# A change to a kernel

A Trainium2 kernel in raw Bass. Each change is traced through the code before it is run; then its result is given, and at the end why.

## The inputs

From the reference program:

~~~python
D_MODEL = 1024
BATCH = 1
SEQ = 1024
DEPTH = 1
NORM_EPS = 1e-6
RWKV_HEAD = 64
RWKV_HEADS = 8
RWKV_DIM = RWKV_HEADS * RWKV_HEAD
DECAY_LORA = 64
ICLR_LORA = 64
GATE_LORA = 160
GN_EPS = 64e-5
MLA_HEADS = 8
Q_LORA = 256
KV_LORA = 128
NOPE_DIM = 64
ROPE_DIM = 32
V_DIM = 64
ROPE_THETA = 10000.0
Q_BLOCK = 128
D_FF = 4 * D_MODEL
RWKV_SIZES = (RWKV_DIM, RWKV_DIM, RWKV_DIM, DECAY_LORA, ICLR_LORA, GATE_LORA)
RWKV_COLS = 3 * RWKV_DIM + DECAY_LORA + ICLR_LORA + GATE_LORA
IN_SIZES = (RWKV_COLS, Q_LORA, KV_LORA, ROPE_DIM, D_MODEL, D_MODEL)
IN_COLS = RWKV_COLS + Q_LORA + KV_LORA + ROPE_DIM + 2 * D_MODEL
kernel_name = 'hybrid_rwkv7_mla_gated_block'
_drawn_inputs = setup_inputs
def setup_inputs(seed: int = 0) -> dict:
    key = jax.random.key(seed)
    ks = jax.random.split(key, 32)
    f32 = jnp.float32
    L = DEPTH
    def nrm(k, shape, scale):
        return jax.random.normal(k, shape, f32) * scale
    def gain(k, shape):
        return 1.0 + 0.05 * jax.random.normal(k, shape, f32)
    return {
        'x': jax.random.normal(ks[0], (BATCH, SEQ, D_MODEL), f32),
        'positions': jnp.broadcast_to(jnp.arange(SEQ, dtype=jnp.int32)[None, :], (BATCH, SEQ)),
        'norm_mix': gain(ks[1], (L, D_MODEL)),
        'w_in': nrm(ks[2], (L, D_MODEL, IN_COLS), D_MODEL ** -0.5),
        'mu_shift': jax.random.uniform(ks[3], (L, RWKV_COLS), f32, 0.0, 1.0),
        'w0': jax.random.uniform(ks[4], (L, RWKV_DIM), f32, -6.0, 1.0),
        'w_up': nrm(ks[5], (L, DECAY_LORA, RWKV_DIM), 0.5 * DECAY_LORA ** -0.5),
        'a0': nrm(ks[6], (L, RWKV_DIM), 0.5),
        'a_up': nrm(ks[7], (L, ICLR_LORA, RWKV_DIM), 0.5 * ICLR_LORA ** -0.5),
        'g_up': nrm(ks[8], (L, GATE_LORA, RWKV_DIM), GATE_LORA ** -0.5),
        'k_k': 0.85 + 0.05 * jax.random.normal(ks[9], (L, RWKV_DIM), f32),
        'k_a': gain(ks[10], (L, RWKV_DIM)),
        'r_k': nrm(ks[11], (L, RWKV_HEADS, RWKV_HEAD), 0.1),
        'ln_w': gain(ks[12], (L, RWKV_DIM)),
        'ln_b': nrm(ks[13], (L, RWKV_DIM), 0.02),
        'w_o_rwkv': nrm(ks[14], (L, RWKV_DIM, D_MODEL), RWKV_DIM ** -0.5),
        'q_norm': gain(ks[15], (L, Q_LORA)),
        'w_uq': nrm(ks[16], (L, Q_LORA, MLA_HEADS * (NOPE_DIM + ROPE_DIM)), Q_LORA ** -0.5),
        'kv_norm': gain(ks[17], (L, KV_LORA)),
        'w_ukv': nrm(ks[18], (L, KV_LORA, MLA_HEADS * (NOPE_DIM + V_DIM)), KV_LORA ** -0.5),
        'w_o_mla': nrm(ks[19], (L, MLA_HEADS * V_DIM, D_MODEL), (MLA_HEADS * V_DIM) ** -0.5),
        'w_out': nrm(ks[20], (L, D_MODEL, D_MODEL), D_MODEL ** -0.5),
        'norm_ffn': gain(ks[21], (L, D_MODEL)),
        'w_ff_up': nrm(ks[22], (L, D_MODEL, D_FF), D_MODEL ** -0.5),
        'w_ff_down': nrm(ks[23], (L, D_FF, D_MODEL), D_FF ** -0.5),
        'norm_final': gain(ks[24], (D_MODEL,)),
    }
def setup_inputs(seed=0):
    import zlib
    import numpy as np
    out = dict(_drawn_inputs(seed))
    spreads = {}
    factors = {'w_up': 7.22,
     'k_k': 29.616,
     'k_a': 3.076,
     'ln_w': 17.054,
     'ln_b': 40.959,
     'q_norm': 8.0,
     'kv_norm': 8.0,
     'norm_ffn': 3.563,
     'r_k': 3.512}
    for name, (base, spread) in spreads.items():
        noise = np.random.default_rng([zlib.crc32(name.encode()), seed]).standard_normal(out[name].shape)
        drawn = base * np.exp(spread * noise) if base else spread * noise
        out[name] = jnp.asarray(drawn.astype(out[name].dtype))
    for name, factor in factors.items():
        out[name] = (out[name] * factor).astype(out[name].dtype)
    return out
~~~

## The kernel

This version passes the check below. Parts that the changes do not touch are left out, as marked.

~~~python
import numpy as np
import concourse.bass as bass
from concourse import mybir
from contextlib import ExitStack
F32, F32R, I32 = mybir.dt.float32, mybir.dt.float32r, mybir.dt.int32
ALU = mybir.AluOpType
ACT = mybir.ActivationFunctionType
AXX = mybir.AxisListType.X
P = 128
T, D, FF = 1024, 1024, 4096
NT, KD, NF = T // P, D // P, FF // P
HALF = 512
NH = 8
RH = 64
RD = NH * RH
RC = RD // P
# ... lines 17 to 23 left out
CH = 64
NC = T // CH
BL = 32
# ... lines 27 to 65 left out
BANKS = (2, 6, 7, 4, 5, 3, 0, 1)
def evacuated_act(n):
    return sum(kind in "qk" or kind == "v" and j % 2 == 0 for kind, _, j in OUTS[:n + 1])
# ... lines 69 to 74 stand in the diff
def halves(u):
    return 1 if u // NH < 4 else 2
# ... lines 77 to 84 left out
        self.sem, self.base, self.n = sem, 0, 0
# ... lines 86 to 90 left out
        self.outer, self.per = self.base + self.n, per
# ... lines 92 to 97 left out
        self.sem, self.start = sem, start
# ... lines 99 to 127 left out
NS = NG // 2
ND = len(DOWN) * NS
def down_loads(s):
    return sum(1 + sum(at is not None for at in DOWN[t // NS][1:3]) for t in range(s % 2, s + 1, 2))
# ... lines 132 to 137 left out
def program(nc, a, out):
    ctx = ExitStack()
    top = {}
    def place(at_kb, *tensors):
        with ExitStack() as here:
            if at_kb:
                here.enter_context(nc.sbuf_tensor(f"gap{len(top)}", [P, int(at_kb * KB)], F32))
            got = [here.enter_context(nc.sbuf_tensor(n, s, t)) for n, s, t in tensors]
        used = at_kb + sum(int(np.prod(s[1:])) for _, s, _ in tensors) / KB
        top[tensors[0][0]] = used
        assert used <= 207, (tensors[0][0], used)
        return got
    def sem(name):
        return ctx.enter_context(nc.semaphore(name))
    with ctx:
        (ident, vcol, vrow, bones, small, cneg, cmask, cosv, sinv, kr, rope_t,
         lam, sbon, psums, bsel) = place(
# ... lines 155 to 158 left out
            ("lam", [P, RC, NC], F32), ("sbon", [P, NT, RC, 2], F32), ("psums", [P, 2, NT * NH], F32),
# ... lines 160 to 192 left out
        zdif, zw, iclr, kk, rn, cum, einv, edec, ar, zk, bT = place(
            107.25, ("zdif", [P, T], F32), ("zw", [P, T], F32), ("iclr", [P, T], F32), ("kk", [P, T], F32),
            ("rn", [P, T], F32), ("cum", [P, T], F32), ("einv", [P, T], F32), ("edec", [P, NC, CH + 1], F32),
            ("ar", [P, RC, 2, T], F32), ("zk", [P, RC, T], F32), ("bT", [P, RC, T], F32))
        wau = cmask[:].rearrange("p a b -> p (a b)")
        lcs = rope_t[:].rearrange("p a h j -> p (a h j)")
        lst, = place(203.3125, ("lst", [P, NT * 2 * BL], F32))
# ... lines 200 to 210 stand in the diff
        assert top["mq_even"] <= 91 and top["tt"] <= 139.3125 and top["zdif"] == 203.3125
        mq = (mq_even, mq_odd)
# ... lines 213 to 255 left out
        for w, at in (("A11", 179), ("A22", 183), ("A12", 59), ("S3", 63), ("S2", 67), ("S1", 187), ("S4", 191)):
            split[w] = place(at, (f"{w}_hi", [P, 4, P], F32R), (f"{w}_lo", [P, 4, P], F32R))
        c1, = place(71, ("c1", [P, 2, HALF], F32))
# ... lines 259 to 275 left out
        z_raw = [place(at, (f"z_raw{n}", [P, 2, HALF], F32))[0] for n, at in enumerate((107, 111, 119, 123))]
# ... lines 277 to 290 left out
        ps = [ctx.enter_context(nc.psum_tensor(f"bank{i}", [P, 512], F32)) for i in range(8)]
# ... lines 292 to 324 left out
        s_rs = sem("q_rope_summed")
# ... lines 326 to 386 left out
        s_iba = sem("inverse_blocks_evacuated_act")
        s_ibd = sem("inverse_blocks_evacuated_dve")
        s_wm = sem("mv_product")
        s_we = sem("mv_evacuated")
        s_twm = sem("solved_mv_product")
# ... lines 392 to 398 stand in the diff
        s_st = sem("state_ready")
        s_ym = sem("y_product")
        s_yc = sem("y_centered")
# ... lines 402 to 409 left out
        s_yt = sem("yT_evacuated")
# ... lines 411 to 451 left out
        dch, ach, pch = Chain(sem("dve_chain")), Chain(sem("act_chain")), Chain(sem("pool_chain"))
# ... lines 453 to 458 left out
        def uq_parts(dst, src):
# ... lines 460 to 463 left out
            return [(rope[:, :, 0], by_group[:, :, :, NOPE:QH]),
# ... lines 465 to 472 stand in the diff
            return slice(CH * (m ^ h), CH * (m ^ h) + CH)
        def by_pair(x):
            return x.rearrange("p (q h v) -> p q h v", h=2, v=RH)
# ... lines 476 to 481 left out
        with nc.Block() as block:
            @block.sync
            def _(sp):
# ... lines 485 to 489 left out
                for name, rows, w in VROWS[4:]:
                    r0 = VAT[name]
                    src = a["r_k"][0].rearrange("(r q) k -> r (q k)", r=rows) if name == "r_k" else a[name][0].rearrange("(r w) -> r w", w=P)
                    sp.dma_start(vrow[r0:r0 + rows, 0:w], src).then_inc(s_vec, 16)
# ... lines 494 to 503 left out
                def store_chunk(w):
# ... lines 505 to 508 left out
                    elif n == NRC - 2:
# ... lines 510 to 512 left out
                    elif n == NRC - 1:
# ... lines 514 to 517 left out
                    elif 2 * RC <= n < 3 * RC:
# ... lines 519 to 530 left out
                sp.dma_start(kT[NOPE:QH, 1:NH, :], kT[NOPE:QH, 0:1, :].to_broadcast([ROPE, NH - 1, T])).then_inc(s_rd, 16)
                sp.wait_ge(s_eg, 16)
                for k in range(4):
                    g, j = k // 2, k % 2
                    sp.wait_ge(s_rs, k + 1)
# ... lines 536 to 601 left out
                sp.wait_ge(s_pj, 2 * NW)
                sp.wait_ge(s_ibm, 2 * RC)
# ... lines 604 to 610 stand in the diff
                def load_wo(n, b):
                    for w in range(2):
# ... lines 613 to 616 left out
                sp.wait_ge(s_iba, 2 * RC)
                sp.wait_ge(s_ibd, 2 * RC)
# ... lines 619 to 625 stand in the diff
                for h in range(2):
                    sp.wait_ge(s_m[h], 2 * NT)
# ... lines 628 to 630 left out
                sp.wait_ge(s_ym, NT - 2)
# ... lines 632 to 636 left out
                sp.wait_ge(s_ym, NT)
# ... lines 638 to 752 left out
            def _(pool):
                pch(pool, nc.gpsimd.memset(small[:, 250:251], NORM_EPS))
                pch(pool, nc.gpsimd.memset(ident[:], 0.0))
# ... lines 756 to 760 left out
                pch(pool, nc.gpsimd.memset(cneg[:], 0.0))
                nc.gpsimd.affine_select(out=cneg[:], in_=cneg[:], compare_op=ALU.is_ge, fill=NEG, base=0,
                                        pattern=[[-1, P]], channel_multiplier=1).then_inc(s_cst2, 1)
                def rotate(x1, x2, o1, o2, cos, sin, t):
# ... lines 765 to 767 left out
                    pch(pool, nc.gpsimd.tensor_tensor(t[3], x1, sin, ALU.mult))
# ... lines 769 to 772 left out
                nc.gpsimd.tensor_scalar(cosn[:], cosv[:].unsqueeze(2).to_broadcast([P, NT, NH, 16]), 1.0, 0.0, ALU.mult, ALU.add)
                for w, sign in enumerate((-1.0, 1.0)):
                    ins = nc.gpsimd.tensor_scalar(sinn[:, :, :, w, :], sinv[:].unsqueeze(2).to_broadcast([P, NT, NH // 2, 16]),
# ... lines 776 to 782 left out
                for k in range(4):
# ... lines 784 to 787 left out
                    nc.gpsimd.tensor_tensor(qr[:, j, :], rp_cos[:], rp_sin[:], ALU.add).then_inc(s_rs, 1)
# ... lines 789 to 803 left out
                pch(pool, nc.gpsimd.memset(cmask[:, 1, :], 1.0))
                for w, base in ((0, -1), (1, 0)):
                    pch(pool, nc.gpsimd.affine_select(out=cmask[:, 1, w * P:(w + 1) * P], in_=cmask[:, 1, w * P:(w + 1) * P],
                                                      compare_op=ALU.is_ge, fill=0.0, base=base, pattern=[[1, P]],
                                                      channel_multiplier=-1))
                for r in (0, CH):
                    for w, kind in enumerate((1, 0, 1)):
                        ins = nc.gpsimd.tensor_scalar(cm3[r:r + CH, w * CH:(w + 1) * CH], cmask[r:r + CH, 1, kind * P + r:kind * P + r + CH],
                                                      1.0, 0.0, ALU.mult, ALU.add)
                        if (r, w) != (CH, 2):
                            pch(pool, ins)
# ... lines 815 to 817 left out
                pch(pool, nc.gpsimd.memset(xs[:], 0.0))
                nc.gpsimd.memset(xs[:].rearrange("p b s t -> p b (s t)")[:, :, 0:BL * BL:BL + 1], 1.0).then_inc(s_x0, 1)
                pool.wait_ge(s_x0, 1)
                pool.wait_ge(s_xst, 32)
                nc.gpsimd.memset(tt[:], 0.0).then_inc(s_z0z, 1)
# ... lines 823 to 829 stand in the diff
                pool.wait_ge(s_ls, 48 * RC)
# ... lines 831 to 847 stand in the diff
                        for h in range(2):
                            v0 = slice(h * RH, (h + 1) * RH)
                            ins = nc.gpsimd.tensor_scalar(bonus(i)[:, c * P + h * RH:c * P + (h + 1) * RH], nat[:, i % 3, c, 3, v0],
# ... lines 851 to 853 left out
                    nc.gpsimd.tensor_tensor(bonus(i), bonus(i), lnb[:], ALU.add).then_inc(s_bv, 1)
                    pool.wait_ge(s_bv, i + 1)
                def finish_y(i):
                    y = yc[:, i % 3, :]
                    pool.wait_ge(s_yn, i + 1)
                    pch(pool, nc.gpsimd.tensor_tensor(y, y, lnw[:], ALU.mult))
                    nc.gpsimd.tensor_tensor(y, y, bonus(i), ALU.add).then_inc(s_pn, 1)
                    pool.wait_ge(s_pn, i + 1)
# ... lines 862 to 868 stand in the diff
                            pool.wait_ge(s_m[h], 2 * NT)
                        make_bonus(NT - 2)
                    if i >= 2:
# ... lines 872 to 879 stand in the diff
                    nc.gpsimd.tensor_tensor(b11r[:, :, sl], t2r[:, :, sl], b11r[:, :, sl], ALU.subtract).then_inc(s_tp.sem, 1)
# ... lines 881 to 889 left out
            def _(act):
# ... lines 891 to 910 left out
                for name, rows, w in VROWS[:4]:
                    r0 = VAT[name]
                    if name == "mu_tail":
                        for q in range(TAIL_STORES):
                            act.dma_start(vrow[r0:r0 + rows, q * w:(q + 1) * w],
                                          a["mu_shift"][0:1, RWKV_COLS - w:RWKV_COLS]).then_inc(s_vec, 16)
                        continue
                    src = a["mu_shift"][0, 0:rows * P] if name == "mu" else a[name][0]
                    act.dma_start(vrow[r0:r0 + rows, 0:w], src.rearrange("(r w) -> r w", w=P)).then_inc(s_vec, 16)
# ... lines 920 to 1002 left out
                def evac_fill(n, g, bank, func):
                    act.wait_ge(s_cp, NT + 3 + 2 * n + g)
                    act.wait_ge(s_wcl, KD + 2 + n)
                    nc.scalar.activation(fz[:, g * HALF:(g + 1) * HALF], ps[bank][:], func).then_inc(s_ce, 1)
# ... lines 1007 to 1110 left out
                def inverse_first(c):
                    act.wait_ge(s_ibm, c + 1)
                    nc.scalar.activation(xg[0:BL, 16 * c:16 * c + 16, :], ps[4 + c][0:BL, :].rearrange("p (n t) -> p n t", t=BL),
                                         ACT.Copy).then_inc(s_iba, 1)
                def inverse_second(c):
                    act.wait_ge(s_ibm, RC + c + 1)
                    nc.scalar.activation(tt[0:BL, 16 * c:16 * c + 16, BL:CH], ps[4 + c][0:BL, :].rearrange("p (n t) -> p n t", t=BL),
                                         ACT.Copy).then_inc(s_iba, 1)
# ... lines 1119 to 1146 left out
                def nat_evac(i, c):
                    act.wait_ge(s_tn, RC * i + c + 1)
                    if i >= 3:
                        act.wait_ge(s_ym, i - 2)
                        act.wait_ge(s_nv, i - 2)
                    nc.scalar.activation(nat[:, i % 3, c], ps[0][:].rearrange("p (w v) -> p w v", v=P), ACT.Copy).then_inc(s_nat, 1)
                def w_evac(i, hs):
                    n = 2 * i + hs
                    act.wait_ge(s_wm, n + 1)
                    to = by_pair(wv[:, n % 2, :])
                    src = [ps[3 + h][:, 0:P].rearrange("p (q v) -> p q v", v=RH) for h in range(2)]
                    nc.scalar.activation(to[:, :, 0], src[0], ACT.Copy)
                    for m in range(2):
                        ins = nc.scalar.activation(to[turned(0, m), :, 1], src[1][turned(1, m)], ACT.Copy)
                    ins.then_inc(s_we, 1)
                def tw_evac(i, hs):
                    n = 2 * i + hs
                    act.wait_ge(s_twm, n + 1)
                    if i >= 2:
                        act.wait_ge(s_us, 2 * (i - 1))
                    for h in range(2):
                        ins = nc.scalar.activation(by_pair(taw[:, i % 2, hs * 256:(hs + 1) * 256])[:, :, h],
                                                   ps[3 + h][:, P:2 * P].rearrange("p (q v) -> p q v", v=RH), ACT.Copy)
                    ins.then_inc(s_tw, 1)
                def tat_evac(i, hs):
                    act.wait_ge(s_tam, 2 * i + hs + 1)
                    if i >= 2:
                        act.wait_ge(s_us, 2 * (i - 1))
                    for m in range(2):
                        nc.scalar.activation(tat[:, i % 2, m, 2 * hs:2 * hs + 2], ps[1 + m][:, 384:512].rearrange("p (c t) -> p c t", t=CH),
                                             ACT.Copy).then_inc(s_tat, 1)
                def square_y(i):
                    act.wait_ge(s_yc, i + 1)
                    if i:
                        act.wait_ge(s_ysr, i)
                    nc.scalar.activation(ysq[:], yc[:, i % 3, :], ACT.Square).then_inc(s_ysq, 1)
# ... lines 1183 to 1185 left out
                def evac_y(i):
                    act.wait_ge(s_ytm, i + 1)
                    nc.scalar.activation(vT[:, i, :, :], ps[yT_bank(i)][:].rearrange("p (c t) -> p c t", t=P), ACT.Copy).then_inc(s_yt, 1)
# ... lines 1189 to 1195 stand in the diff
                        act.wait_ge(s_gup, 64)
                        nc.scalar.activation(gupt_hi[TW:2 * TW, :], gupt_in[TW:2 * TW, :], ACT.Copy).then_inc(s_zh, 1)
                    elif n == 1:
                        nc.scalar.activation(gup0_hi[:], gup0[:, 0:RD - P], ACT.Copy)
                        nc.scalar.activation(gup0_last[:], gup0[:, RD - P:RD], ACT.Copy).then_inc(s_zh, 1)
# ... lines 1201 to 1210 stand in the diff
                        o_high(0)
                        o_high(1)
# ... lines 1213 to 1217 left out
                    if j < NT:
                        nat_evac(j, 2)
# ... lines 1220 to 1225 left out
                        root_y(i - 2)
                    if j < NT:
# ... lines 1228 to 1233 stand in the diff
                def g_evac(n):
                    act.wait_ge(s_gm, n + 1)
# ... lines 1236 to 1370 left out
                def copy_c1(g):
# ... lines 1372 to 1374 left out
                    nc.scalar.activation(c1[:, g % 2, :], ps[g % 2][:], ACT.Copy).then_inc(s_c1, 1)
# ... lines 1376 to 1489 left out
            def _(dve):
# ... lines 1491 to 1609 left out
                for n, (kind, g, j) in enumerate(OUTS):
                    sl, bank = slice(g * HALF, (g + 1) * HALF), ps[BANKS[n % 8]]
# ... lines 1612 to 1614 left out
                    if kind == "x":
                        if 2 * g + j:
                            dve.wait_ge(s_rs, 2 * g + j)
                        nc.vector.tensor_tensor(rp_cos[:], bank[:], cosT[:, sl], ALU.mult).then_inc(s_qd, 1)
                    elif kind == "rot":
                        nc.vector.tensor_tensor(rp_sin[:], bank[:], sinT[:, sl], ALU.mult).then_inc(s_qd, 1)
                    elif kind == "v":
                        nc.vector.tensor_copy(vm[:, j, :], bank[:]).then_inc(s_qd, 1)
                    else:
                        nc.vector.tensor_copy((qT if kind == "q" else kT)[0:NOPE, 2 * j + 1, sl], bank[NOPE:P, :]).then_inc(s_qd, 1)
# ... lines 1625 to 1685 left out
                def shift(w):
                    n, slot = WINDOWS[w][1], w % 2
                    to = (ar[:, n, 1, :] if n < RC else zk[:, n - RC, :] if n < 2 * RC else zw[:] if n == 3 * RC else zdif[:])
# ... lines 1689 to 1727 left out
                def scale_ab(c):
# ... lines 1729 to 1736 left out
                    nc.vector.scalar_tensor_tensor(kk[:], ar[:, c, 1, :], col("r_k", c), zk[:, c, :], ALU.mult, ALU.mult).then_inc(s_rk, 1)
# ... lines 1738 to 1762 left out
                def inverse_first(c):
                    dve.wait_ge(s_ibm, c + 1)
                    nc.vector.tensor_copy(xg[CH:CH + BL, 16 * c:16 * c + 16, :],
                                          ps[4 + c][CH:CH + BL, :].rearrange("p (n t) -> p n t", t=BL)).then_inc(s_ibd, 1)
                def inverse_second(c):
                    dve.wait_ge(s_ibm, RC + c + 1)
                    nc.vector.tensor_copy(tt[CH:CH + BL, 16 * c:16 * c + 16, BL:CH],
                                          ps[4 + c][CH:CH + BL, :].rearrange("p (n t) -> p n t", t=BL)).then_inc(s_ibd, 1)
                def invert(r0, r1):
# ... lines 1772 to 1774 left out
                    for r in range(r0, r1):
                        cols, rows = r + 1, BL - 1 - r
                        shape = [P, 2, cols, rows]
                        prod = xprod[:, :, 0:cols * rows].rearrange("p b (s t) -> p b s t", t=rows)
                        later = xs[:, :, 0:cols, r + 1:BL]
                        dch(dve, nc.vector.tensor_tensor(prod, lp[:, :, r + 1:BL, r].unsqueeze(2).to_broadcast(shape),
                                                         xs[:, :, 0:cols, r:r + 1].to_broadcast(shape), ALU.mult))
# ... lines 1782 to 1834 left out
                def mask(i, hs):
                    for h in range(2):
                        dve.wait_ge(s_pr[h], 2 * i + hs + 1)
                        if i >= 3:
                            dve.wait_ge(s_ym, i - 2)
                        nc.vector.tensor_tensor(mq[h][:, i % 3, 2 * hs:2 * hs + 2].rearrange("p c w t -> p c (w t)"),
                                                ps[1 + h][:, 0:384].rearrange("p (c q) -> p c q", c=2),
                                                cm3.unsqueeze(1).to_broadcast([P, 2, 3 * CH]), ALU.mult).then_inc(s_m[h], 1)
                def u_add(n):
# ... lines 1844 to 1846 left out
                    if i >= 2:
                        dve.wait_ge(s_ym, i - 1)
                    for h in range(2):
                        ins = nc.vector.tensor_tensor(by_pair(usb[:, i % 2, :])[r:r + CH, :, h], ps[5 + h][r:r + CH, 0:256].rearrange("p (c v) -> p c v", v=RH),
                                                      by_pair(taw[:, i % 2, :])[turned(h, n % 2), :, h], ALU.add)
                    ins.then_inc(s_us, 1)
# ... lines 1853 to 1872 stand in the diff
                    dve.wait_ge(s_ysr, i + 1)
                    nc.vector.tensor_scalar(small[:, 40:48], small[:, 56:64], 1.0 / RH, GN_EPS, ALU.mult, ALU.add).then_inc(s_yv, 1)
                def y_scale(i):
                    dve.wait_ge(s_yr, i + 1)
                    inv_root(small[:, 64:72], small[:, 48:56], small[:, 40:48], small[:, 72:80])
                    y = yc[:, i % 3, :].rearrange("p (h v) -> p h v", v=RH)
                    nc.vector.tensor_tensor(y, y, small[:, 64:72].unsqueeze(2).to_broadcast([P, NH, RH]), ALU.mult).then_inc(s_yn, 1)
                def finish_y(i):
# ... lines 1881 to 1883 left out
                    dch(dve, nc.vector.tensor_tensor(yc[:, i % 3, :], yc[:, i % 3, :], lnw[:], ALU.mult))
                    nc.vector.tensor_tensor(yc[:, i % 3, :], yc[:, i % 3, :], bonus_last[:, i - (NT - 2), :], ALU.add).then_inc(s_pn, 1)
# ... lines 1886 to 1930 left out
                def y_gated(g, c):
                    dve.wait_ge(s_ge, RC * g + c + 1)
                    dve.wait_ge(s_yt, NT // 2 * (g + 1))
# ... lines 1934 to 2051 left out
                def sums_low(dst, raw, at):
                    for k in range(4):
                        dve.wait_ge(*s_hTh(at + k + 1))
# ... lines 2055 to 2062 left out
                def weight_sum(w, g):
                    ua, ub = up_a[g % 2], up_b[g % 2]
                    at = ("S1", "S2", "S3", "S4").index(w)
# ... lines 2066 to 2080 left out
                def block11(g):
# ... lines 2082 to 2086 left out
                    nc.vector.tensor_tensor(f11[:, g % 2, :], c1[:, g % 2, :], ps[(4, 5)[g] if g < 2 else 7][:], ALU.add).then_inc(s_add, 1)
                def v_sum(g):
# ... lines 2089 to 2094 left out
                    nc.vector.tensor_tensor(vsum[:], c1[:, g % 2, :], ps[2][:], ALU.add).then_inc(s_add, 1)
# ... lines 2096 to 2276 left out
            def _(pe):
# ... lines 2278 to 2292 left out
                def project_c(i, k0=0, k1=KD):
                    if i >= 2 and k0 == 0:
                        pe.wait_ge(s_ce, i - 1)
                    tok = slice(i * P, (i + 1) * P)
# ... lines 2297 to 2339 left out
                def project(n):
                    kind, g, j = OUTS[n]
                    bank = ps[BANKS[n % 8]]
# ... lines 2343 to 2350 left out
                    if kind == "v":
                        tok = slice(j * P, (j + 1) * P)
# ... lines 2353 to 2429 left out
                def fill(bank, g, j0, j1):
                    for j in range(j0, j1):
                        k = j // 3
                        st, mv = ((fw_hi, uT[0]), (fw_lo, uT[0]), (fw_hi, uT[1]))[j % 3]
# ... lines 2434 to 2525 left out
                def l_products(c):
# ... lines 2527 to 2529 left out
                    for i in range(NT):
                        for h, m in ((0, 0), (1, 1), (0, 1), (1, 0)):
                            rows, tok = slice(64 * h, 64 * h + 64), slice(i * P + CH * m, i * P + CH * m + CH)
# ... lines 2533 to 2536 left out
                def inverse_first():
                    pe.wait_ge(s_zz, 16 * 8)
                    pe.wait_ge(*s_bn(1))
                    for n in range(NT * NH):
                        for m in range(2):
                            rows = slice(CH * m, CH * m + CH)
# ... lines 2543 to 2546 left out
                def inverse_second():
                    for n in range(NT * NH):
                        if n % 16 == 0:
                            pe.wait_ge(s_iba, n // 16 + 1)
                            pe.wait_ge(s_ibd, n // 16 + 1)
                        for m in range(2):
                            rows = slice(CH * m, CH * m + CH)
# ... lines 2554 to 2578 left out
                def naturals(i, c):
                    tok = slice(i * P, (i + 1) * P)
                    if i or c:
                        pe.wait_ge(s_nat, RC * i + c)
                    if i == NT // 2 and c == 0:
                        pe.wait_ge(s_v, 32 * RC)
                    for w, src in enumerate((ar[:, c, 0, tok], bT[:, c, tok], zk[:, c, tok], vT[:, i, c, :])):
                        ins = nc.tensor.transpose(ps[0][:, w * P:(w + 1) * P], src, ident[:])
                    ins.then_inc(s_tn, 1)
                def products(i, hs):
                    if i and hs == 0:
                        pe.wait_ge(s_tat, 4 * i)
                    for h in range(2):
                        if i or hs:
                            pe.wait_ge(s_m[h], 2 * i + hs)
                    for q in range(2):
                        c = 2 * hs + q
                        for h, m in tiles:
                            rows, tok = slice(64 * h, 64 * h + 64), slice(i * P + CH * m, i * P + CH * m + CH)
                            nc.tensor.matmul(ps[1 + h][CH * m:CH * m + CH, q * 192:q * 192 + CH], bT[rows, c, tok], ar[rows, c, 1, tok],
                                             start=True, stop=True)
                        for h, m in tiles:
                            rows, tok = slice(64 * h, 64 * h + 64), slice(i * P + CH * m, i * P + CH * m + CH)
                            ins = nc.tensor.matmul(ps[1 + h][CH * m:CH * m + CH, q * 192 + CH:q * 192 + 3 * CH], zk[rows, c, tok],
                                                   ar[rows, c, :, tok], start=True, stop=True)
                            if q == 1 and m == 1 - h:
                                ins.then_inc(s_pr[h], 1)
                def mv(i, hs):
                    pe.wait_ge(s_nat, RC * i + 2 * hs + 2)
                    for h in range(2):
                        pe.wait_ge(s_m[h], 2 * i + hs + 1)
                    if i or hs:
                        pe.wait_ge(s_tw, 2 * i + hs)
                    for q in range(2):
                        for h in range(2):
                            for m in range(2):
                                rows = slice(CH * m, CH * m + CH)
                                ins = nc.tensor.matmul(ps[3 + h][turned(h, m), q * RH:(q + 1) * RH],
                                                       mq[h][rows, i % 3, 2 * hs + q, 1, :],
                                                       nat[rows, i % 3, 2 * hs + q, 3, h * RH:(h + 1) * RH], start=True, stop=True)
                    ins.then_inc(s_wm, 1)
                def solve_mv(i, hs):
                    pe.wait_ge(s_we, 2 * i + hs + 1)
                    for q in range(2):
                        for h in range(2):
                            for m in range(2):
                                rows, v0 = slice(CH * m, CH * m + CH), (2 * q + h) * RH
                                ins = nc.tensor.matmul(ps[3 + h][turned(h, m), P + q * RH:P + (q + 1) * RH], tt[rows, 16 * (2 * hs + q) + 2 * i + h, :],
                                                       wv[rows, (2 * i + hs) % 2, v0:v0 + RH], start=True, stop=True)
                    ins.then_inc(s_twm, 1)
                def solve_a(i, hs):
                    pe.wait_ge(s_nat, RC * i + 2 * hs + 2)
                    for h in range(2):
                        pe.wait_ge(s_m[h], 2 * i + 2)
                    if i or hs:
                        pe.wait_ge(s_tat, 2 * (2 * i + hs))
                    for c in (2 * hs, 2 * hs + 1):
                        for m, h in tiles:
                            rows, o = slice(CH * m, CH * m + CH), 384 + (c % 2) * CH
                            ins = nc.tensor.matmul(ps[1 + m][64 * h:64 * h + 64, o:o + CH],
                                                   nat[rows, i % 3, c, 0, h * RH:(h + 1) * RH], tt[rows, 16 * c + 2 * i + h, :],
                                                   start=True, stop=True)
                    ins.then_inc(s_tam, 1)
                def u_product(n):
                    i, m = n // 2, n % 2
                    pe.wait_ge(s_tat, 4 * (i + 1))
# ... lines 2645 to 2655 stand in the diff
                    pe.wait_ge(s_us, n + 1)
                    for c in range(RC):
                        for w in range(2):
                            for h in range(2):
                                o = ps[5][64 * h:64 * h + 64, 256 + c * RH:256 + (c + 1) * RH]
                                v0 = slice(h * RH, (h + 1) * RH)
                                if w == 0:
                                    nc.tensor.matmul(o, nat[r:r + CH, i % 3, c, 2, v0], nat[r:r + CH, i % 3, c, 3, v0],
                                                     start=True, stop=False)
                                else:
                                    ins = nc.tensor.matmul(o, nat[r:r + CH, i % 3, c, 1, v0],
# ... lines 2667 to 2696 stand in the diff
                        pe.wait_ge(s_yc, i + 2)
                        if i:
                            pe.wait_ge(s_yt, i)
                    else:
                        pe.wait_ge(s_yt, i - 1)
# ... lines 2702 to 2704 left out
                    for c in range(RC):
                        ins = nc.tensor.transpose(ps[yT_bank(i)][:, c * P:(c + 1) * P], yc[:, i % 3, c * P:(c + 1) * P], ident[:])
# ... lines 2707 to 2757 stand in the diff
                    c, sl = n % RC, slice((n // RC) * HALF, (n // RC + 1) * HALF)
                    hi = gup0_hi[:, c * P:(c + 1) * P] if c < RC - 1 else gup0_last[:]
                    lo = gup0_lo[:, c * P:(c + 1) * P]
                    if n == RC:
# ... lines 2762 to 2767 stand in the diff
                    nc.tensor.matmul(ps[g_bank(n)][:], gupt[0:NS3, c * P:(c + 1) * P], sgt_r[0:NS3, sl],
                                     start=False, stop=True).then_inc(s_gm, 1)
# ... lines 2770 to 2785 left out
                pe.wait_ge(s_yc, NT)
                for b in range(2):
                    pe.wait_ge(s_ul, 3 + b + 1)
                    for g in range(2):
                        if b == 0:
                            pe.wait_ge(s_ge, 5 + g)
                        elif g == 0:
# ... lines 2793 to 2796 left out
                pe.wait_ge(s_yt, NT)
# ... lines 2798 to 2803 left out
                def transpose_h(i):
# ... lines 2805 to 2808 left out
                    elif i >= 6:
# ... lines 2810 to 2855 left out
                def pair(g, par, n, first, more, rows=None):
# ... lines 2857 to 2860 left out
                    if rows is not None:
                        pe.wait_ge(*s_hTl(rows))
# ... lines 2863 to 2915 left out
                for q in range(len(DOWN) - 1):
# ... lines 2917 to 2922 left out
                    at = [down_splits(NS * q + g - 1) + 2 for g in range(NS)]
# ... lines 2924 to 2957 left out
~~~

## The check

Each version is built for the chip and then run in the instruction-level simulator with its race detector on. The run must end, and the outputs must be finite and agree with the reference within bounds. A version can fail by a data race, a semaphore race, a deadlock, NaN or inf, wrong values, a read of memory that it has not written, or a refusal by the build. The simulator fills memory that was never written with NaN and refuses most reads of bytes that still belong to an earlier tile.

## Change 1, to the kernel above

~~~diff
--- before.py
+++ after.py
@@ -69,6 +69,7 @@
 def evacuated_dve(n):
     return TABLES + sum(kind != "v" or j % 2 == 1 for kind, _, j in OUTS[:n + 1])
 FILL_UNITS = 16
+STATES = 6
 INV_FREQ = (1.0 / (np.float32(10000.0) ** (np.arange(ROPE // 2, dtype=np.float32) * np.float32(2.0 / ROPE)))).astype(np.float32)
 ROUND_MAGIC = 1.5 * 2.0 ** 23
 TWO_PI = (6.28125, 0.0019350051879882812, 3.01991598e-07)
@@ -200,11 +201,11 @@
         lp, xs, xprod, zt = place(111.25, ("lp", [P, 2, BL, BL], F32), ("xs", [P, 2, BL, BL], F32), ("xprod", [P, 2, 256], F32),
                                   ("zt", [P, BL, BL], F32))
         tt, zl, xg = place(107.25, ("tt", [P, NT * NH, CH], F32), ("zl", [P, NT * NH, BL], F32), ("xg", [P, NT * NH, BL], F32))
-        (mq_even, mq_odd, ysq, lnw, lnb, nat, yc, taw, tat, statebd, state, usb, wv, bonus_odd) = place(
+        (mq_even, mq_odd, ysq, lnw, lnb, nat, yc, taw, tat, state, usb, wv, bonus_odd) = place(
             11, ("mq_even", [P, 3, RC, 3, CH], F32), ("mq_odd", [P, 3, RC, 3, CH], F32), ("ysq", [P, RD], F32),
             ("lnw", [P, RD], F32), ("lnb", [P, RD], F32), ("nat", [P, 3, RC, 4, P], F32), ("yc", [P, 3, RD], F32),
             ("taw", [P, 2, RD], F32), ("tat", [P, 2, 2, RC, CH], F32),
-            ("statebd", [P, 4, RC, P], F32), ("state", [P, 2, RC, RH], F32),
+            ("state", [P, STATES, RC, RH], F32),
             ("usb", [P, 2, RD], F32), ("wv", [P, 2, 256], F32), ("bonus_odd", [P, RD], F32))
         stmp, = place(9.75, ("stmp", [P, RC, RH], F32))
         vT, = place(91, ("vT", [P, NT, RC, P], F32))
@@ -392,7 +393,7 @@
         s_tw = sem("solved_mv_evacuated")
         s_tam = sem("solved_a_product")
         s_tat = sem("solved_a_evacuated")
-        s_sbd = sem("state_block_diagonal")
+        s_rs = sem("y_state_terms")
         s_um = sem("u_product")
         s_us = sem("u_ready")
         s_sm = sem("state_product")
@@ -465,8 +466,9 @@
                     (rope[:, :, 1, :, 0:half], by_group[:, :, :, NOPE + half:QH]),
                     (rope[:, :, 1, :, half:ROPE], by_group[:, :, :, NOPE:NOPE + half]),
                     (dst[:, 2 * 2 * P:].rearrange("p (h c) -> p h c", c=NOPE), heads[:, :, 0:NOPE])]
-        def y_bank(i):
-            return 6 if i == NT - 1 else 7
+        def y_part(i, h):
+            bank, o = ((6, 0), (5, 0))[h] if i == NT - 1 else ((7, 0), (4, 0))[h] if i == NT - 2 else ((7, 0), (6, 256))[h]
+            return ps[bank][:, o:o + 256]
         def g_bank(n):
             return (1, 3, 4, 5)[n % 4]
         def turned(h, m):
@@ -604,7 +606,7 @@
                 sp.wait_ge(s_gs[0], 16 * stored_gates(NW - 1 - (NW - 1) % 2))
                 sp.wait_ge(s_gs[1], 16 * stored_gates(NW - 1 - NW % 2))
                 load_v(NT // 2, NT)
-                sp.wait_ge(s_tam, 1)
+                sp.wait_ge(s_tam, 2)
                 sp.dma_start(lnw[:], a["ln_w"][0:1, :].partition_broadcast(P)).then_inc(s_ln, 16)
                 sp.dma_start(lnb[:], a["ln_b"][0:1, :].partition_broadcast(P)).then_inc(s_ln, 16)
                 wo_d = [a[n][0].rearrange("(k p) n -> p k n", p=P) for n in ("w_o_rwkv", "w_o_mla")]
@@ -619,7 +621,7 @@
                 sp.dma_start(gup0[:], a["g_up"][0][0:P, :]).then_inc(s_gup, 16)
                 for r in range(3):
                     sp.dma_start(gupt_in[r * TW:(r + 1) * TW, :], a["g_up"][0][P:LORA_G, :]).then_inc(s_gup, 16)
-                sp.wait_ge(s_tam, 2)
+                sp.wait_ge(s_tam, 4)
                 sp.wait_ge(s_zl, 3)
                 sp.dma_start(oraw[:], o_dram[:]).then_inc(s_or, 16)
                 sp.wait_ge(s_nat, RC * NT)
@@ -823,7 +825,6 @@
                 nc.gpsimd.memset(xg[:], 0.0).then_inc(s_z0z, 1)
                 pool.wait_ge(s_z0z, 2)
                 pool.wait_ge(s_pj, 2 * NW)
-                pch(pool, nc.gpsimd.memset(statebd[:], 0.0))
                 nc.gpsimd.memset(state[:, 0], 0.0).then_inc(s_st, 1)
                 pool.wait_ge(s_st, 1)
                 pool.wait_ge(s_ln, 32)
@@ -831,17 +832,6 @@
                 pool.wait_ge(*s_bn(1))
                 def bonus(i):
                     return bonus_last[:, i - (NT - 2), :] if i >= NT - 2 else bonus_odd[:] if i % 2 else rope_t[:].rearrange("p a h j -> p (a h j)")
-                def spread_state(k):
-                    pool.wait_ge(s_st, k + 1)
-                    if k >= 4:
-                        pool.wait_ge(s_ym, (k - 4) // 2 + 1)
-                    for h in range(2):
-                        r = slice(64 * h, 64 * h + 64)
-                        ins = nc.gpsimd.tensor_scalar(statebd[r, k % 4, :, r], state[r, k % 2, :, :], 1.0, 0.0, ALU.mult, ALU.add)
-                        if h == 0:
-                            pch(pool, ins)
-                    ins.then_inc(s_sbd, 1)
-                    pool.wait_ge(s_sbd, k)
                 def make_bonus(i):
                     pool.wait_ge(s_nat, RC * (i + 1))
                     for c in range(RC):
@@ -862,7 +852,6 @@
                 for i in range(NT):
                     if 1 <= i < NT - 1:
                         make_bonus(i - 1)
-                    spread_state(2 * i + 1)
                     if i == NT - 1:
                         pool.wait_ge(s_nat, RC * NT)
                         for h in range(2):
@@ -872,8 +861,6 @@
                         finish_y(i - 2)
                     if i == NT - 1:
                         make_bonus(NT - 1)
-                    if i + 1 < NT:
-                        spread_state(2 * i + 2)
                 for j in range(3):
                     sl = slice(j * P, (j + 1) * P)
                     pool.wait_ge(*s_ts(2 * j + 2))
@@ -1189,7 +1176,7 @@
                 def o_high(c):
                     act.wait_ge(s_or, 16)
                     if c == 0:
-                        act.wait_ge(s_tam, NT)
+                        act.wait_ge(s_tam, 2 * NT)
                     nc.scalar.activation(oin[0][:, c, :], oraw[:, c, :], ACT.Copy).then_inc(s_wch, 1)
                 def round_gup(n):
                     if n == 0:
@@ -1201,10 +1188,10 @@
                     else:
                         nc.scalar.activation(gupt[0:TW, :], gupt_in[0:TW, :], ACT.Copy)
                         nc.scalar.activation(gupt[2 * TW:NS3, :], gupt_in[2 * TW:NS3, :], ACT.Copy).then_inc(s_zh, 1)
+                nat_evac(0, 0)
                 for i in range(-1, NT):
                     j = i + 1
                     if j < NT:
-                        nat_evac(j, 0)
                         nat_evac(j, 1)
                         w_evac(j, 0)
                     if i == NT - 1:
@@ -1228,6 +1215,8 @@
                         nat_evac(j, 3)
                         w_evac(j, 1)
                         tat_evac(j, 1)
+                        if j + 1 < NT:
+                            nat_evac(j + 1, 0)
                         tw_evac(j, 1)
                     if 0 <= i < 3:
                         round_gup(i)
@@ -1853,20 +1842,26 @@
                 def state_update(n):
                     dve.wait_ge(s_sm, n + 1)
                     dch(dve, nc.vector.tensor_tensor(stmp[:], ps[5][:, 256:512].rearrange("p (c v) -> p c v", v=RH),
-                                                     state[:, n % 2], ALU.add))
-                    if n >= 2:
-                        dve.wait_ge(s_sbd, n - 1)
-                    nc.vector.tensor_tensor(state[:, (n + 1) % 2], stmp[:], lam[:, :, n:n + 1].to_broadcast([P, RC, RH]),
+                                                     state[:, n % STATES], ALU.add))
+                    if n + 1 >= STATES:
+                        dve.wait_ge(s_ym, (n + 1 - STATES) // 2 + 1)
+                    nc.vector.tensor_tensor(state[:, (n + 1) % STATES], stmp[:], lam[:, :, n:n + 1].to_broadcast([P, RC, RH]),
                                             ALU.mult).then_inc(s_st, 1)
                 def y_center(i):
                     dve.wait_ge(s_ym, i + 1)
-                    y3 = ps[y_bank(i)][:].rearrange("p (h v) -> p h v", v=RH)
-                    dch(dve, nc.vector.tensor_reduce(small[:, 32:40], y3, AXX, ALU.add))
+                    y = [y_part(i, h).rearrange("p (c v) -> p c v", v=RH) for h in range(2)]
+                    nc.vector.tensor_reduce(small[:, 32:36], y[0], AXX, ALU.add)
+                    dch(dve, nc.vector.tensor_reduce(small[:, 36:40], y[1], AXX, ALU.add))
                     dch(dve, nc.vector.tensor_scalar(small[:, 32:40], small[:, 32:40], 1.0 / RH, None, ALU.mult))
                     if i >= 3:
                         dve.wait_ge(s_ytm, i - 2)
-                    nc.vector.tensor_tensor(yc[:, i % 3, :].rearrange("p (h v) -> p h v", v=RH), y3,
-                                            small[:, 32:40].unsqueeze(2).to_broadcast([P, NH, RH]), ALU.subtract).then_inc(s_yc, 1)
+                    to = yc[:, i % 3, :].rearrange("p (c h v) -> p c h v", h=2, v=RH)
+                    nc.vector.tensor_tensor(to[:, :, 0], y[0], small[:, 32:36].unsqueeze(2).to_broadcast([P, RC, RH]), ALU.subtract)
+                    for m in range(2):
+                        at = turned(1, m)
+                        ins = nc.vector.tensor_tensor(to[turned(0, m), :, 1], y[1][at],
+                                                      small[at, 36:40].unsqueeze(2).to_broadcast([CH, RC, RH]), ALU.subtract)
+                    ins.then_inc(s_yc, 1)
                 def y_var(i):
                     dve.wait_ge(s_ysq, i + 1)
                     nc.vector.tensor_reduce(small[:, 56:64], ysq[:].rearrange("p (h v) -> p h v", v=RH), AXX, ALU.add).then_inc(s_ysr, 1)
@@ -2645,11 +2640,13 @@
                     pe.wait_ge(s_st, n + 1)
                     if n:
                         pe.wait_ge(s_us, n)
+                    if m and i >= 2:
+                        pe.wait_ge(s_yc, i - 1)
                     for c in range(RC):
                         for h in range(2):
                             rows = slice(64 * h, 64 * h + 64)
                             ins = nc.tensor.matmul(ps[5 + h][CH * m:CH * m + CH, c * RH:(c + 1) * RH], tat[rows, i % 2, m, c, :],
-                                                   state[rows, n % 2, c, :], start=True, stop=True)
+                                                   state[rows, n % STATES, c, :], start=True, stop=True)
                     ins.then_inc(s_um, 1)
                 def state_product(n):
                     i, r = n // 2, CH * (n % 2)
@@ -2667,30 +2664,36 @@
                                                            usb[r:r + CH, i % 2, c * P + h * RH:c * P + (h + 1) * RH],
                                                            start=False, stop=True)
                     ins.then_inc(s_sm, 1)
-                def y_product(i, c0, c1):
-                    yb = ps[y_bank(i)]
-                    if c0 == 0:
-                        pe.wait_ge(s_us, 2 * i + 2)
-                        pe.wait_ge(s_sbd, 2 * i + 1)
-                        if 1 <= i < NT - 1:
-                            pe.wait_ge(s_yc, i)
-                        if 2 <= i < NT - 1:
-                            pe.wait_ge(s_yt, min(i - 1, NT - 4))
-                    for c in range(c0, c1):
+                def y_state(i):
+                    pe.wait_ge(s_us, 2 * i + 2 if i == NT - 1 else 2 * i + 3 if i == NT - 2 else 2 * i + 4)
+                    pe.wait_ge(s_st, 2 * i + 2)
+                    if 1 <= i < NT - 1:
+                        pe.wait_ge(s_yc, i)
+                    if 2 <= i < NT - 1:
+                        pe.wait_ge(s_yt, min(i - 1, NT - 4))
+                    for b in range(0, RC, 2):
                         for m in range(2):
-                            r = CH * m
-                            nc.tensor.matmul(yb[r:r + CH, c * P:(c + 1) * P], ar[:, c, 1, i * P + r:i * P + r + CH],
-                                             statebd[:, (2 * i + m) % 4, c, :], start=(c == c0), stop=False, skip_group_check=True)
-                    for c in range(c0, c1):
+                            for c in (b, b + 1):
+                                for h in range(2):
+                                    rows, tok = slice(64 * h, 64 * h + 64), slice(i * P + CH * m, i * P + CH * m + CH)
+                                    ins = nc.tensor.matmul(y_part(i, h)[turned(h, m), c * RH:(c + 1) * RH], ar[rows, c, 1, tok],
+                                                           state[rows, (2 * i + m) % STATES, c, :], start=(c == 0), stop=False,
+                                                           skip_group_check=True)
+                    ins.then_inc(s_rs, 1)
+                def y_product(i):
+                    pe.wait_ge(s_us, 2 * i + 2)
+                    pe.wait_ge(s_rs, i + 1)
+                    for c in range(RC):
                         for w in range(2):
                             for h in range(2):
                                 o = slice(c * P + h * RH, c * P + (h + 1) * RH)
-                                for r in (0, CH):
+                                for m in range(2):
+                                    r = CH * m
                                     moved = usb[r:r + CH, i % 2, o] if w else nat[r:r + CH, i % 3, c, 3, h * RH:(h + 1) * RH]
-                                    ins = nc.tensor.matmul(yb[r:r + CH, o], mq[h][r:r + CH, i % 3, c, 0 if w else 2, :], moved,
+                                    ins = nc.tensor.matmul(y_part(i, h)[turned(h, m), c * RH:(c + 1) * RH],
+                                                           mq[h][r:r + CH, i % 3, c, 0 if w else 2, :], moved,
                                                            start=False, stop=(w == 1), skip_group_check=True)
-                    if c1 == RC:
-                        ins.then_inc(s_ym, 1)
+                    ins.then_inc(s_ym, 1)
                 def transpose_y(i):
                     pe.wait_ge(s_pn, i + 1)
                     if i < NT - 4:
@@ -2707,51 +2710,47 @@
                     ins.then_inc(s_ytm, 1)
                 pe.wait_ge(s_v, 16 * RC)
                 pe.wait_ge(s_ze, 2 * NW)
+                naturals(0, 0)
                 for i in range(-1, NT - 1):
                     j = i + 1
                     if i >= 0:
                         u_product(2 * i)
-                    if j < NT:
-                        naturals(j, 0)
-                        products(j, 0)
-                    if 0 <= i:
+                    products(j, 0)
+                    if i >= 0:
                         state_product(2 * i)
-                    if j < NT:
-                        naturals(j, 1)
-                        products(j, 1)
-                        mv(j, 0)
+                    naturals(j, 1)
+                    products(j, 1)
+                    mv(j, 0)
                     if i >= 0:
                         u_product(2 * i + 1)
-                    if j < NT:
-                        naturals(j, 2)
+                    naturals(j, 2)
                     if i >= 3:
                         transpose_y(i - 3)
-                    if j < NT:
-                        if j == 0:
-                            pe.wait_ge(s_iba, RC + RC)
-                            pe.wait_ge(s_ibd, RC + RC)
-                        solve_a(j, 0)
-                        solve_mv(j, 0)
-                    if i >= 0 and j < NT:
+                    if j == 0:
+                        pe.wait_ge(s_iba, RC + RC)
+                        pe.wait_ge(s_ibd, RC + RC)
+                    solve_a(j, 0)
+                    solve_mv(j, 0)
+                    if i >= 0:
                         state_product(2 * i + 1)
-                    if j < NT:
-                        naturals(j, 3)
                     if i >= 1:
-                        y_product(i - 1, 0, 3)
-                    if j < NT:
-                        mv(j, 1)
-                        solve_a(j, 1)
+                        y_state(i - 1)
+                    naturals(j, 3)
                     if i >= 1:
-                        y_product(i - 1, 3, RC)
-                    if j < NT:
-                        solve_mv(j, 1)
+                        y_product(i - 1)
+                    mv(j, 1)
+                    solve_a(j, 1)
+                    if j + 1 < NT:
+                        naturals(j + 1, 0)
+                    solve_mv(j, 1)
                 u_product(2 * NT - 2)
                 state_product(2 * NT - 2)
-                y_product(NT - 2, 0, 2)
+                y_state(NT - 2)
                 u_product(2 * NT - 1)
-                y_product(NT - 2, 2, RC)
+                y_product(NT - 2)
+                y_state(NT - 1)
                 transpose_y(NT - 4)
-                y_product(NT - 1, 0, RC)
+                y_product(NT - 1)
                 pe.wait_ge(s_zh, 6)
                 pe.wait_ge(s_zl, 4)
                 for n in range(2 * RC):
@@ -2762,6 +2761,8 @@
                         transpose_y(NT - 3)
                     if n >= 4:
                         pe.wait_ge(s_ge, n - 3)
+                    elif n >= 2:
+                        pe.wait_ge(s_yc, NT - 3 + n)
                     nc.tensor.matmul(ps[g_bank(n)][:], hi, sg_r[:, 0, sl], start=True, stop=False)
                     nc.tensor.matmul(ps[g_bank(n)][:], lo, sg_r[:, 0, sl], start=False, stop=False)
                     nc.tensor.matmul(ps[g_bank(n)][:], hi, sg_r[:, 1, sl], start=False, stop=False)
~~~

### Trace

1. The diff, hunk by hunk.
- `STATES = 6` is added.
- `place(11, ...)`: `statebd` is removed, `state` goes from 2 to 6 slots, and `usb`, `wv`, `bonus_odd` move down.
- `s_sbd` is removed and `s_rs = sem("y_state_terms")` is added.
- `y_bank` becomes `y_part(i, h)`: banks 7/6 (columns 256:512 of bank 6), 7/4 for i=6, 6/5 for i=7.
- `s_tam` thresholds rise 1 to 2, 2 to 4, NT to 2*NT.
- Pool: the `statebd` memset and `spread_state` are gone.
- ACT: `nat_evac(j+1, 0)` runs one trip ahead.
- DVE: `state_update` is modulo 6 and waits `s_ym`; `y_center` reads two parts and turns odd heads back.
- PE: `u_product` gains a `s_yc` wait for m=1; `y_product` splits into `y_state` and `y_product`; `naturals(j+1, 0)` runs ahead; the gate loop waits `s_yc` for n=2,3.

2. Space. KB per partition: 11 + 9 + 9 (mq) = 29, ysq 31, lnw 33, lnb 35, nat 24 gives 59, yc 65, taw 69, tat 73, state 6 gives 79, usb 83, wv 85, bonus_odd 87. The old end was 91, where `vT` starts. There is no overflow. Earlier occupants of 73 to 87 are in left-out lines. All of this range was already used by the same group.

3. State ring. `state_update(n)` writes slot (n+1)%6. n=5 writes slot 0 and waits `s_ym` >= 1, so y_product(0), reader of states 0 and 1, is done. n=6 writes slot 1 and again waits 1. n=14 writes slot 3 and waits (15-6)//2+1 = 5; y_product(4), with states 8 and 9, frees slot 9%6 = 3. Can it hang? state_update(2i+1) needs y_product(i-2), issued in trip i-1, before state_product(2i+1). It closes. The first reads are of slot 0, cleared by Pool before `s_st` reaches 1, and later slots follow `s_st` >= n+1.

4. The reordered naturals. PE trip i: `mv(j,1)`, `solve_a(j,1)`, `naturals(j+1,0)`, `solve_mv(j,1)`. ACT: `w_evac(j,1)`, `tat_evac(j,1)`, `nat_evac(j+1,0)`, `tw_evac(j,1)`. The orders agree. nat_evac(j+1,0) waits `s_ym` >= j-1, which is y_product(j-2) = y_product(i-1), issued earlier in the same trip. Slot (j+1)%3 equals (j-2)%3, whose last PE reader is that product. It closes.

5. Thresholds. `solve_a` increments `s_tam` once per (i, hs), 16 in all. Thresholds 2, 4 and 16 are reachable: `solve_a(0,1)` needs neither `lnw` nor any Pool bonus work, and `solve_a(1,1)` needs no `oraw`. ACT's wait for 16 belongs to the last part of the sequence, after all `tat_evac`. Pool's wait on `s_ln` 32 no longer delays any state through `spread_state`.

6. y_center. For h=1, `turned(1, m)` is 64(m^1) and the output is `to[turned(0, m), :, 1]`, 64m. y_product writes tokens m of odd heads to `turned(1, m)`, so tokens come back to their rows. The mean `small[at, 36:40]` stands on the same partitions as the PSUM operand. The only PSUM tensor input is `y[1]`. The operands are legal and the values right. The first reduce has no increment, but VectorE is FIFO and the second carries the chain.

7. Flags. y_state starts at c=0 separately for each h and each m. The Trainium skill's PSUM page says a start clears the bank on the written quadrants, so c=1..3 find cleared bits and overwrite, and y_product adds. Between y_state(i-1) and y_product(i-1) no start is issued into banks 7 or 6 (naturals go to bank 0). For i=6, u_product(15) starts in banks 5 and 6 while y(6) lives in 7 and 4. For i=7, banks 6 and 5 at columns 0:256 are written after `s_us` >= 16 and `s_st` >= 16. No partial sum is lost.

8. The new semaphore. Line 324 already has `s_rs = sem("q_rope_summed")`. Line 396 binds `s_rs` again in the same function `program`, before the Block bodies. Which semaphore do the older users get? The sync line `sp.wait_ge(s_rs, k + 1)`, Pool's `nc.gpsimd.tensor_tensor(qr[:, j, :], ...).then_inc(s_rs, 1)` and DVE's `dve.wait_ge(s_rs, 2 * g + j)` are all in closures built after line 396, so all use "y_state_terms". The rope exchange still works: Pool counts 1 to 4 and the waits for 1 to 4 meet those counts, since y_state comes much later, behind `s_v` and `s_us`. But the semaphore stands at 4 when y_state(0) starts.

9. Trips with real values. y_product(0) waits `s_rs` >= 1: already 4. y_product(3) waits 4: already met. y_product(4) waits 5: y_state(0) suffices. y_product(6) waits 7: y_state(2) suffices. y_product(7) waits 8: y_state(3) suffices. The wait never proves that y_state(i) has completed.

10. Does anything need that proof? y_state(i) reads contraction rows 64h and writes `y_part(i, h)[turned(h, m)]`. Bank 7 (h=0), partitions 64:128, is written from row tile 0. y_product(i) reads rows CH*m: m=1, h=0 writes bank 7, partitions 64:128, from row tile 1. Bank 6, partitions 64:128, is written by y_state from row tile 1 and by y_product m=0 from row tile 0. So different row tiles write one bank and quadrant. The Trainium skill's PSUM page says such writes must be kept apart by software and raise a collision if simultaneous. Queue order of TensorE is stated not to be enough across row tiles.

11. Could another wait order them? y_product's `s_us` >= 2i+2 comes from u_add, which precedes y_state. `naturals(j,3)` waits on `s_nat` of the preceding transpose, not on y_state. For i=6 only u_product(15) stands between, waiting `s_st`, `s_us`, `s_yc` 6 and tat, none derived from y_state(6). No semaphore orders the pair. The former version used full-height `statebd` matmuls for the state term, so this two-tile overlap did not exist there. The same concern is visible in `if m and i >= 2: pe.wait_ge(s_yc, i - 1)`: for m=1, bank 6, partitions 64:128, is rewritten from row tile 1 after y_product wrote it from row tile 0.

12. Bank 6 against y_center. u_product(2i) (m=0) writes bank 6, partitions 0:64, without waiting on y_center(i-2), which reads bank 6. It is safe only if DVE places that y_center after u_add(2i). Those lines are left out.

13. Remaining places. Gate bank 4 (n=2) waits `s_yc` 7, after y_center(6); bank 5 (n=3) waits 8. y_state(6) in bank 4 waits `s_us` 15, so the last `taw` evacuation should be over, since u_add(14) reads all of `taw`.

14. Weighing. The counts are reachable, so a hang is unlikely. Values, if executed in order, are right. Pool's increments precede PE's, so a semaphore race is less likely. The fault met first is at y_product(0): the rebound `s_rs` already holds 4, and writes by different row tiles to banks 7 and 6 are unordered. The forecast is a data race on PSUM. The doubt is whether the detector follows row tiles.

Verdict before the run: it fails with a data race (chance of passing: 30 in 100).

### Result

The version failed with a data race.

~~~text
PsumBankConflict: PSUM bank conflict (core 0): PE WRITE(bank7) and the earlier PE WRITE(bank7) both use PSUM bank 7, partitions 64-95, and nothing orders them: the earlier instruction is PE instruction #3424 and engine PE is only synchronized with PE instructions through #3377. PSUM collision: two Tensor Engine matmuls from different row tiles (stationary operands at SBUF partitions 0 and 64, tiling mode 64x64) write the same PSUM bank quadrant (partitions 64-127 and 64-127) without ordering. The PE array runs different row tiles of one tiling mode concurrently; on trn2 this is NRT error 1004 (PSUM_COLLISION) at 4 or more fp32 columns per matmul and silently wrong sums at 1-2 columns.
Prior Instruction I-12012 :  PE Matmult out=[dt.float32@bank7_set+32960:[[512, 64], [1, 64]]] in=[dt.float32@state_set+448:[[1536, 64], [1, 64]], dt.float32@ar_set+7232:[[8192, 64], [1, 64]]] start_tensor_calc=False stop_tensor_calc=False tile_size=(64, 64) tile_position=(0, 64) 
Current Instruction I-12022 :  PE Matmult out=[dt.float32@bank7_set+32768:[[512, 64], [1, 64]]] in=[dt.float32@nat_set+393600:[[6144, 64], [1, 64]], dt.float32@mq_even_set+147584:[[2304, 64], [1, 64]]] start_tensor_calc=False stop_tensor_calc=False tile_size=(64, 64) tile_position=(64, 64) 
~~~

## Trying a fix

Steps 8 to 10 found this fault. `s_rs` is rebound and holds 4 from Pool's rope increments, so y_product's wait proves nothing; #3424 (`state`, row 0) and I-12022 (`nat`, row 64) collide on bank 7. The y_state count needs its own name.

~~~diff
--- before.py
+++ after.py
@@ -394,5 +394,5 @@
         s_tam = sem("solved_a_product")
         s_tat = sem("solved_a_evacuated")
-        s_rs = sem("y_state_terms")
+        s_ystate = sem("y_state_terms")
         s_um = sem("u_product")
         s_us = sem("u_ready")
@@ -2680,8 +2680,8 @@
                                                            state[rows, (2 * i + m) % STATES, c, :], start=(c == 0), stop=False,
                                                            skip_group_check=True)
-                    ins.then_inc(s_rs, 1)
+                    ins.then_inc(s_ystate, 1)
                 def y_product(i):
                     pe.wait_ge(s_us, 2 * i + 2)
-                    pe.wait_ge(s_rs, i + 1)
+                    pe.wait_ge(s_ystate, i + 1)
                     for c in range(RC):
                         for w in range(2):
~~~

With its own semaphore, y_product(i) waits for count i + 1, which only the last matmul of y_state(i) can supply, and y_state(i) is always issued first, so no deadlock arises. The rope users keep `q_rope_summed`. Both semaphores already existed, so no total changes. The remaining risk is a second conflict resting on left-out lines: `y_center` against bank 6, the `taw` waits or `yT_bank`. The printed waits point to a pass. Chance of passing: 84 in 100.

The patched version passed the check.

The pass confirms that y_product's wait on a separate count removes the reported conflict. It does not show which old increments mattered, and the patched version was not run on a chip. The patch cures the fault: `s_ystate` starts at 0 and rises once per `y_state`. It gives up only the unordered overlap of `y_state(i)` with `y_product(i)`; the ring, the split and the early naturals stay. No other printed place needs mending.

## Why change 1 failed

The Trainium skill's PSUM page leaves the ordering of row tiles in one bank to software. Its TensorE page says matmuls complete in program order, so an increment on the last one suffices. Formerly the state term used full-height `statebd` matmuls. Whether a chip would hit the fault is unclear (not run): `naturals(j, 3)` puts a semaphore wait and four full-height transposes before `y_product(0)`, which makes overlap unlikely.

The trace in hindsight. Steps 8 to 11 decided it: rebound name, count of 4, different row tiles, no other ordering.

False: step 8, "Line 324 already has": the left-out range ends at 324, so the line is 325, or 326 after the change. Step 3, "y_product(0), reader of states 0 and 1": `y_state(0)` reads them; `y_product(0)` only follows it on PE. Step 13, "u_add(14) reads all of `taw`": it has i=7, so it reads only slot 1, and one 64-row half of it for each `h`.

Step 12, "safe only if": a `y_center(i-2)` placed on DVE before `state_update(2i-1)` would be ordered too, because `u_product(2i)` waits `s_st` >= 2i+1.

Step 12 rested on left-out DVE order and step 13 on `u_add`'s unseen waits. The patched version keeps both, so the checker accepts them; the chip is not settled. The result also settles step 14's doubt: the detector follows row tiles.

To carry over. When a change adds a semaphore, search the whole function for that name, then count every increment its closures send to the new object before the first wait. Where matmuls of different row tiles of one tiling mode share a PSUM bank and quadrant, a wait or an explicit drain between them must prove the earlier ones complete.
